# A change to a kernel

A Trainium2 kernel in Tile for eight cores. Each change is traced through the code before it is run; then its result is given, and at the end why.

## The inputs

From the reference program:

~~~python
D_MODEL = 1024
BATCH = 1
SEQ = 1024
DEPTH = 1
CHUNK = 64
D_MIX = D_MODEL
D_POOL = D_MIX // 2
POOL_WINDOWS = (2, 4, 8, 16)
N_POOL_GROUPS = len(POOL_WINDOWS)
POOL_GROUP = D_POOL // N_POOL_GROUPS
D_SGU = D_MIX - D_POOL
SGU_HEADS = 4
SGU_HEAD_DIM = D_SGU // SGU_HEADS
SGU_BLOCK = 128
D_IN = D_POOL + 2 * D_SGU
PEER_HEADS = 8
N_KEYS = 128
N_EXPERTS = N_KEYS * N_KEYS
PEER_TOPK = 16
D_QUERY = 256
D_HALF = D_QUERY // 2
PEER_TOKEN_BLOCK = 128
EPS = 1e-6
kernel_name = "hybrid_pool_sgu_peer_block"
_drawn_inputs = setup_float32
def setup_float32(seed: int = 0) -> dict:
    key = jax.random.key(0)
    ks = jax.random.split(key, 16)
    f32 = jnp.float32
    L, D = DEPTH, D_MODEL
    x = jax.random.normal(ks[0], (BATCH, SEQ, D), f32)
    norm1_g = 1.0 + 0.02 * jax.random.normal(ks[1], (L, D), f32)
    w_in = jax.random.normal(ks[2], (L, D, D_IN), f32) * D ** -0.5
    pool_w = jax.random.normal(ks[3], (L, N_POOL_GROUPS, POOL_GROUP, POOL_GROUP), f32) * POOL_GROUP ** -0.5
    pool_scale = 1.0 + 0.02 * jax.random.normal(ks[4], (L, D_POOL), f32)
    sgu_norm_g = 1.0 + 0.02 * jax.random.normal(ks[5], (L, D_SGU), f32)
    sgu_w = jax.random.normal(ks[6], (L, SGU_HEADS, SGU_BLOCK, SGU_BLOCK), f32) * SGU_BLOCK ** -0.5
    sgu_b = 1.0 + 0.02 * jax.random.normal(ks[7], (L, SGU_HEADS, SGU_BLOCK), f32)
    w_out = jax.random.normal(ks[8], (L, D_MIX, D), f32) * D_MIX ** -0.5
    norm2_g = 1.0 + 0.02 * jax.random.normal(ks[9], (L, D), f32)
    peer_wq = jax.random.normal(ks[10], (L, D, PEER_HEADS * D_QUERY), f32) * D ** -0.5
    peer_keys = jax.random.normal(ks[11], (L, 2, PEER_HEADS, N_KEYS, D_HALF), f32) * D_HALF ** -0.5
    peer_u = jax.random.normal(ks[12], (L, N_EXPERTS, D), f32) * D ** -0.5
    peer_v = jax.random.normal(ks[13], (L, N_EXPERTS, D), f32) * PEER_HEADS ** -0.5
    final_g = 1.0 + 0.02 * jax.random.normal(ks[14], (D,), f32)
    return {"x": x, "norm1_g": norm1_g, "w_in": w_in, "pool_w": pool_w,
            "pool_scale": pool_scale, "sgu_norm_g": sgu_norm_g, "sgu_w": sgu_w,
            "sgu_b": sgu_b, "w_out": w_out, "norm2_g": norm2_g, "peer_wq": peer_wq,
            "peer_keys": peer_keys, "peer_u": peer_u, "peer_v": peer_v,
            "final_g": final_g}
def setup_float32(seed=0):
    import zlib
    import numpy as np
    out = dict(_drawn_inputs(seed))
    spreads = {}
    factors = {'pool_scale': 11.663,
     'sgu_norm_g': 17.765,
     'sgu_b': 16.108,
     'norm2_g': 9.971,
     'final_g': 8.182}
    for name, (base, spread) in spreads.items():
        noise = np.random.default_rng([zlib.crc32(name.encode()), seed]).standard_normal(out[name].shape)
        drawn = base * np.exp(spread * noise) if base else spread * noise
        out[name] = __import__('jax').numpy.asarray(drawn.astype(out[name].dtype))
    for name, factor in factors.items():
        out[name] = (out[name] * factor).astype(out[name].dtype)
    return out
def setup_inputs():
    return {k: jnp.asarray(v).astype(jnp.bfloat16) for k, v in setup_float32(0).items()}
~~~

## The kernel

This version passes the check below. Parts that the changes do not touch are left out, as marked.

~~~python
from contextlib import ExitStack
import numpy as np
import ml_dtypes
import concourse.bass as bass
import concourse.tile as tile
from concourse import mybir
P = 128
ALL = [list(range(8))]
AF = mybir.ActivationFunctionType
OP = mybir.AluOpType
AX = mybir.AxisListType
F32 = mybir.dt.float32
BF = mybir.dt.bfloat16
I32 = mybir.dt.int32
NEG = -3.0e38
WINDOWS = (2, 4, 8, 16)
def input_shard_spec():
    c = ("core_a", "core_b", "hbm")
    return {"peer_wq": (None, None, c), "peer_keys": (None, None, c, None, None)}
def _bands():
    main = np.zeros((8, P, 4, P), np.float32)
    halo = np.zeros((8, 16, 4, 16), np.float32)
    for c in range(8):
        for g, w in enumerate(WINDOWS):
            for t in range(P):
                pos = c * P + t
                n = min(pos + 1, w)
                for s in range(t - n + 1, t + 1):
                    if s >= 0:
                        main[c, s, g, t] += 1.0 / n
                    else:
                        halo[c, 16 + s, g, t] += 1.0 / n
                main[c, t, g, t] -= 1.0
    b = ml_dtypes.bfloat16
    return main.reshape(8, P, 512).astype(b), halo.reshape(8, 16, 64).astype(b)
def kernel(tc: tile.TileContext, ins: dict, outs: list) -> None:
    nc = tc.nc
    out = outs[0]
    b16 = ml_dtypes.bfloat16
    x = ins["x"][0]
    w_in, w_out, wq = ins["w_in"][0], ins["w_out"][0], ins["peer_wq"][0]
    u_tab, v_tab = ins["peer_u"][0], ins["peer_v"][0]
    band_np, halo_np = _bands()
    band_d = nc.inline_tensor(band_np, name="band_c")
    bhalo_d = nc.inline_tensor(halo_np, name="bhalo_c")
    ident_d = nc.inline_tensor(np.eye(P, dtype=np.float32).astype(b16), name="ident_c")
    iota_i_d = nc.inline_tensor(np.tile(np.arange(P, dtype=np.int32), (P, 1)), name="iotai_c")
    TB, GT = 16, 32
    NS = 40
    ND = P - NS
    T2 = 0
    NU = ND - T2
    DD, XO = NU, NU - 64
    HN = ND - 80
    UB = 12
    iota_e_d = nc.inline_tensor(
        np.tile(np.repeat(np.arange(P, dtype=np.float32), TB), (P, 1)).astype(b16), name="iotae_c")
    sel_np = np.zeros((P, 8, P), np.float32)
    for s in range(8):
        for r in range(8):
            for a in range(16):
                sel_np[r * 16 + a, s, s * 16 + a] = 1.0
    sel_d = nc.inline_tensor(sel_np.reshape(P, 8 * P).astype(b16), name="sel_c")
    with (
        tc.sbuf_pool(name="mem", bufs=1) as mem,
        tc.psum_pool(name="ps", bufs=2) as pp,
    ):
        sizes = {F32: 4, I32: 4, BF: 2}
        cursor = {"E1": 152 * 1024, "L1": 168 * 1024, "G": 190 * 1024}
        limit = {"E1": 190 * 1024, "L1": 184 * 1024, "G": 212832}
        def at(off, shape, dt, name):
            return mem.tile(shape, dt, name=name, offset=off)
        def in_(region, shape, dt, name):
            n = int(np.prod(shape[1:])) * sizes[dt]
            off = cursor[region]
            cursor[region] = off + (n + 31) // 32 * 32
            assert cursor[region] <= limit[region], (region, name)
            return mem.tile(shape, dt, name=name, offset=off)
        x_own = in_("E1", [P, 1024], BF, "x_own")
        x_halo = in_("E1", [16, 1024], BF, "x_halo")
        ident = in_("G", [P, P], BF, "ident")
        w_in_s = at(114688, [P, 3, 8, 512], BF, "w_in_s")
        w_in_v = w_in.rearrange("(k p) (c n) -> p c k n", p=P, n=512)
        def load_w_in(c, k, n, eng=nc.sync):
            eng.dma_start(out=w_in_s[:, c, k:k + n, :], in_=w_in_v[:, c, k:k + n, :])
        vecs = in_("G", [24, P], BF, "vecs")
        load_w_in(2, 0, 2)
        load_w_in(2, 2, 2)
        nc.scalar.dma_start(out=ident[:], in_=ident_d[:, :])
        load_w_in(2, 4, 2, nc.scalar)
        nc.scalar.dma_start(out=vecs[0:8, :], in_=ins["norm1_g"][0].rearrange("(a b) -> a b", b=P))
        nc.scalar.dma_start(out=vecs[8:16, :], in_=ins["norm2_g"][0].rearrange("(a b) -> a b", b=P))
        nc.scalar.dma_start(out=vecs[16:20, :], in_=ins["pool_scale"][0].rearrange("(a b) -> a b", b=P))
        nc.scalar.dma_start(out=vecs[20:24, :], in_=ins["sgu_norm_g"][0].rearrange("(a b) -> a b", b=P))
        pid = nc.sync.partition_id()
        nc.sync.dma_start(out=x_own[:], in_=x[bass.ds(pid * P, P), :])
        nc.sync.dma_start(out=x_halo[:], in_=x[bass.ds((pid * P + 1008) % 1024, 16), :])
        load_w_in(2, 6, 2)
        sgu_w = in_("E1", [P, 4, P], BF, "sgu_w")
        nc.sync.dma_start(out=sgu_w[:], in_=ins["sgu_w"][0].rearrange("h (a r) j -> (h a) r j", r=4))
        for k in range(0, 8, 2):
            load_w_in(0, k, 2)
        band = in_("E1", [P, 512], BF, "band")
        bhalo = in_("E1", [P, 64], BF, "bhalo")
        nc.gpsimd.memset(bhalo[:], 0.0)
        nc.sync.dma_start(out=band[:], in_=band_d[bass.ds(pid, 1), :, :].rearrange("a p f -> (a p) f"))
        nc.sync.dma_start(out=bhalo[0:16, :], in_=bhalo_d[bass.ds(pid, 1), :, :].rearrange("a p f -> (a p) f"))
        pool_w = in_("E1", [P, 4, P], BF, "pool_w")
        nc.sync.dma_start(out=pool_w[:], in_=ins["pool_w"][0].rearrange("g c d -> c g d"))
        for k in range(0, 8, 2):
            load_w_in(1, k, 2)
        sgu_b = in_("E1", [P, 512], BF, "sgu_b")
        nc.sync.dma_start(
            out=sgu_b[:], in_=ins["sgu_b"][0].rearrange("h i -> (h i)").unsqueeze(0).to_broadcast([P, 512]))
        w_out_s = at(139264, [P, 8, 1024], BF, "w_out_s")
        w_out_v = w_out.rearrange("(k p) n -> p k n", p=P)
        for n, k, m in ((0, 0, 4), (0, 4, 4), (1, 0, 4), (1, 4, 2), (1, 6, 2)):
            nc.sync.dma_start(out=w_out_s[:, k:k + m, n * 512:(n + 1) * 512],
                              in_=w_out_v[:, k:k + m, n * 512:(n + 1) * 512])
        keys = at(106 * 1024, [P, 2, P], BF, "keys")
        nc.sync.dma_start(out=keys[:], in_=ins["peer_keys"][0, :, 0].rearrange("p k d -> k p d"))
        wq_s = at(96 * 1024, [P, 8, 256], BF, "wq_s")
        nc.sync.dma_start(out=wq_s[:], in_=wq.rearrange("(k p) n -> p k n", p=P))
        xs = in_("E1", [P, 1024], BF, "xs")
        u_v = u_tab.rearrange("(c i p) d -> c p i d", c=8, p=P)[bass.ds(pid, 1)].rearrange("c p i d -> (c p) i d")
        u_rows = u_tab.rearrange("(c e) d -> c e d", c=8)[bass.ds(pid, 1)].rearrange("c e d -> (c e) d")
        u_h = [at(16384 * n, [P, 8, 1024], BF, f"u_s{n}") for n in range(2)]
        iota_i = in_("G", [P, P], I32, "iota_i")
        EARLY = 4
        for i in range(0, EARLY, 2):
            nc.sync.dma_start(out=u_h[0][:, i:i + 2, :], in_=u_v[:, i:i + 2, :])
        nc.sync.dma_start(out=iota_i[:], in_=iota_i_d[:, :])
        nc.sync.dma_start(out=xs[64:P, :], in_=ins["norm2_g"][0].unsqueeze(0).to_broadcast([64, 1024]))
        mhalf = in_("G", [P, 1], F32, "mhalf")
        nc.gpsimd.memset(mhalf[:], -0.5)
        def rstd_of(ms, rows, nm, lo=0, eps=1e-6):
            r = in_("G", [P, 1], F32, nm + "_r")
            nc.gpsimd.tensor_scalar(r[lo:lo + rows, :], ms, eps, None, OP.add)
            nc.gpsimd.tensor_tensor(r[lo:lo + rows, :], r[lo:lo + rows, :], mhalf[lo:lo + rows, :], OP.pow)
            return r[lo:lo + rows, :]
        def keep_warm(n):
            for _ in range(n):
                pw = pp.tile([P, 512], F32, name="pw", tag="g")
                nc.tensor.matmul(pw[:], warm[:, 0:P], warm[:], start=True, stop=True)
        warm = in_("E1", [P, 512], BF, "warm")
        nc.vector.memset(warm[:], 0.0)
        wg = in_("E1", [P, 1], F32, "wg")
        nc.scalar.activation(wg[:], warm[:, 0:1], AF.Gelu_apprx_tanh)
        keep_warm(11)
        pt = pp.tile([P, 1024], BF, name="pt", tag="tr")
        nc.tensor.transpose(pt[:, 0:24], vecs[:], ident[0:24, 0:24])
        vcol = in_("G", [P, 24], F32, "vcol")
        nc.vector.tensor_copy(vcol[:], pt[:, 0:24])
        g1, g2, psc, gsg = vcol[:, 0:8], vcol[:, 8:16], vcol[:, 16:20], vcol[:, 20:24]
# ... lines 155 to 163 left out
        pt = pp.tile([P, 1024], BF, name="pt", tag="tr")
# ... lines 165 to 170 left out
        pt = pp.tile([P, 1024], BF, name="pt", tag="tr")
# ... lines 172 to 177 left out
        pa = pp.tile([P, 512], F32, name="pa", tag="a")
        pv = pp.tile([P, 512], F32, name="pv", tag="b")
        ph = pp.tile([P, 512], F32, name="ph", tag="b")
        pu = pp.tile([P, 512], F32, name="pu", tag="a")
# ... lines 182 to 187 left out
        pt = pp.tile([P, 1024], BF, name="pt", tag="tr")
# ... lines 189 to 202 left out
        pg = pp.tile([P, 512], F32, name="pg", tag="g")
# ... lines 204 to 217 left out
        pd = pp.tile([P, 512], F32, name="pd", tag="a")
# ... lines 219 to 226 left out
        py = pp.tile([P, 512], F32, name="py", tag="b")
# ... lines 228 to 233 left out
        uT = pp.tile([P, 1024], BF, name="pt", tag="tr")
# ... lines 235 to 239 left out
        ph0 = pp.tile([P, 512], F32, name="ph0", tag="a")
        ph1 = pp.tile([P, 512], F32, name="ph1", tag="b")
# ... lines 242 to 254 left out
        pts = [pp.tile([P, 1024], BF, name="pt", tag=tag) for tag in ("tr", "tr", "g")]
# ... lines 256 to 278 left out
        pt = pp.tile([P, 1024], BF, name="pt", tag="tr")
# ... lines 280 to 283 left out
        for p in range(2):
            pt = pp.tile([P, 1024], BF, name="pt", tag="tr")
# ... lines 286 to 290 left out
        for k2 in range(4):
            pk = pp.tile([P, 2, 256], F32, name="pk", tag="a" if k2 % 2 else "b")
# ... lines 293 to 299 left out
        def u_transpose(i):
            pt = pp.tile([P, 1024], BF, name="pt", tag="tr")
            for k in range(8):
                nc.tensor.transpose(pt[:, k * P:(k + 1) * P], u_h[i // 8][:, i % 8, k * P:(k + 1) * P], ident[:])
            eng = nc.scalar.copy if i % 3 else nc.vector.tensor_copy
            eng(uT_s[:, :, i * P:(i + 1) * P], pt[:].rearrange("p (k e) -> p k e", e=P))
# ... lines 306 to 317 left out
        def after_exchange(dst):
            nc.gpsimd.tensor_copy(dst, xall[0:1, 0:dst.shape[1], 0, 0:2])
# ... lines 320 to 334 left out
        for q4 in range(4):
            for i in range(2 + q4, min(EARLY, 3 + q4)):
                u_transpose(i)
            pq = pp.tile([P, 512], F32, name="pq", tag="a" if q4 % 2 else "b")
# ... lines 339 to 396 left out
        for lo, hi, sem in ((0, 2, 1), (2, 3, 4)):
            pt = pp.tile([P, 1024], BF, name="pt", tag="tr")
# ... lines 399 to 406 left out
        PZ = {}
        def u_block(b):
            i, hf = b // 2, b % 2
            pz = PZ[b] = pp.tile([P, 512], F32, name="pz", tag="a" if hf else "b")
            for k in range(8):
                nc.tensor.matmul(pz[:, 0:4 * NU], uT_s[:, k, i * P:(i + 1) * P],
                                 xall[:, hf * 4:hf * 4 + 4, k, 0:NU], start=k == 0, stop=k == 7)
        def u_act(b):
            i, hf = b // 2, b % 2
            nc.scalar.activation(act_h[i // 8][:, i % 8, hf * 4:hf * 4 + 4, :],
                                 PZ[b][:, 0:4 * NU].rearrange("p (r t) -> p r t", t=NU), AF.Gelu_apprx_tanh)
        for b in range(UB):
            u_block(b)
            u_act(b)
        order_stack = ExitStack()
        order_stack.enter_context(tc.manual_schedule())
        tasks, where = [], {}
        def task(name, eng, cost, deps=(), prio=0.0, fn=None, dma=None, need=None):
            tasks.append((prio, len(tasks), name, eng, cost, tuple(deps), fn, dma, need))
            where[name] = eng
        fin_at, clk = {}, dict(PE=0.0, DVE=0.0, ACT=0.0, POOL=0.0, SP=0.0)
        dma_busy = []
        def dma_end(ready, dur):
            for lo, hi in sorted(dma_busy):
                if ready + dur <= lo:
                    break
                ready = max(ready, hi)
            dma_busy.append((ready, ready + dur))
            return ready + dur
        U1 = 4 * NU * 8 * 0.000515
        VS = (32 - UB) * U1 + 6.0
        ST = 9.2
        NG = NS + T2
        ORDER = list(range(NG))
        TGT = {n: 3.0 + k * (VS + 5.5 * ST - 16.0) / NG for k, n in enumerate(ORDER)}
        idx = in_("G", [P, NG], I32, "idx")
        dots = in_("G", [P, NG], F32, "dots")
        act_s = in_("G", [P, NG], F32, "act_s")
        coef = in_("G", [P, NG], BF, "coef")
        ysp = pp.tile([P, 8, 64], F32, name="ysp", tag="tr")
        xr = [at(off * 1024, [P, 1024], BF, f"xr{off}") for off in (160, 180)]
        xq = [in_("G", [P, 1024], BF, "xq0"), in_("G", [P, 1024], BF, "xq1"),
              at(162 * 1024, [P, 1024], BF, "xq2"), at(12 * 1024, [P, 1024], BF, "xq3")]
        for x4 in xq:
            nc.gpsimd.memset(x4[:], 0.0)
        TMP = (184, 186, 188)
        slots = {"u": [(off, 0.0) for off in (14, 174, 176, 178, 184, 186)], "v": [(off, 0.0) for off in (28, 30, 164, 166, 182, 188)]}
        row, retired = {}, set()
        def take(kind, n):
            slots[kind].sort(key=lambda a: a[1])
            off = slots[kind].pop(0)[0]
            row[kind, n] = (at(off * 1024, [P, 1024], BF, f"{kind}r{n}"), off)
            return row[kind, n][0]
        def release(kind, n, when):
            off = row[kind, n][1]
            if off in TMP and when > VS - 14.0:
                retired.add(off)
            else:
                slots[kind].append((off, when))
        def slot_time(kind):
            def need():
                return min((w for _, w in slots[kind]), default=None)
            return need
        def retire_idle():
            for kind in slots:
                for s in list(slots[kind]):
                    if s[0] in TMP:
                        slots[kind].remove(s)
                        retired.add(s[0])
        def tmp_free():
            return 0.0 if len(retired) == 3 else None
        def fetch_x(k):
            if k < NG:
                n = ORDER[k]
                nc.sync.dma_start(out=xq[k % 4][:].rearrange("(q r) d -> q r d", r=32)[:, 0, :],
                                  in_=xs_d[n + XO:n + XO + 1, :].to_broadcast([4, 1024]))
        def gather(kind, n, tab):
            def fn():
                nc.gpsimd.indirect_dma_start(take(kind, n)[:], None, tab,
                                             bass.IndirectOffsetOnAxis(idx[:, n:n + 1], 0))
            return fn
        by_dve = set()
        def spread(k):
            if k < NG:
                nc.vector.stream_shuffle(xr[k % 2][:].bitcast(F32), xq[k % 4][:].bitcast(F32), [0] * 32)
                fetch_x(k + 4)
        def product(k, n):
            def fn():
                ug, x_n = row["u", n][0], xr[k % 2]
                spread(k + 1)
                if clk["ACT"] > clk["DVE"] + 2.5:
                    by_dve.add(n)
                    nc.vector.scalar_tensor_tensor(ug[:], ug[:], 1.0, x_n[:], OP.mult, OP.mult,
                                                   accum_out=dots[:, n:n + 1])
                    return 1.85
                nc.vector.tensor_tensor(ug[:], ug[:], x_n[:], OP.mult)
            return fn
        def total(n):
            def fn():
                e, ug = slice(n, n + 1), row["u", n][0]
                if n not in by_dve:
                    nc.scalar.activation(ug[:], ug[:], AF.Copy, accum_out=dots[:, e])
                nc.scalar.activation(act_s[:, e], dots[:, e], AF.Gelu_apprx_tanh)
                return 0.15 if n in by_dve else 1.2
            return fn
        def weight(n):
            def fn():
                nc.vector.tensor_tensor(coef[:, n:n + 1], act_s[:, n:n + 1], lT[:, 2, DD + n:DD + n + 1], OP.mult)
            return fn
        def combine(n):
            def fn():
                vr, c = row["v", n][0], n - T2
                for k in range(8):
                    nc.tensor.matmul(ysp[:, k, c:c + 1], vr[:, k * P:(k + 1) * P], coef[:, n:n + 1],
                                     start=True, stop=True)
            return fn
        def make_idx():
            nc.vector.scalar_tensor_tensor(idx[:], lT[:, 0, DD:P], 128.0, lT[:, 1, DD:P], OP.mult, OP.add)
            for k in range(4):
                nc.vector.tensor_copy(xq[k][0:1, 0:2], lT[0:1, 0, 0:2])
                fetch_x(k)
        fin_at["gl"], where["gl"] = 2.3, "SP"
        task("idx", "DVE", 0.4, (), -9.0, make_idx)
        task("x0", "DVE", 0.61, ("idx", "h00"), 1.5, lambda: spread(0))
        for k, n in enumerate(ORDER):
            tg = TGT[n]
            task(f"gu{n}", "POOL", 0.96, ("idx",), tg - 5.0, gather("u", n, u_tab), (0.65, 0.8, 1.5),
                 slot_time("u"))
            prev = (f"tk{ORDER[k - 1]}",) if k else ("x0",)
            task(f"tk{n}", "DVE", 1.23, (f"gu{n}",) + prev, tg, product(k, n))
            task(f"ac{n}", "ACT", 1.2, (f"tk{n}",), tg, total(n))
            task(f"cf{n}", "DVE", 0.07, (f"ac{n}", "gl"), -5.0, weight(n))
            if n >= T2:
                task(f"gv{n}", "POOL", 0.96, ("idx",), tg + 0.5, gather("v", n, v_tab), (0.65, 0.8, 1.5),
                     slot_time("v"))
                task(f"d{n}", "PE", 0.205, (f"cf{n}", f"gv{n}"), 50.0, combine(n))
        def load(dst, src):
            def fn():
                nc.sync.dma_start(out=dst, in_=src)
            return fn
        for k, (nm, dst, src, dur) in enumerate(
                [(f"lv{i}", v_s[:, i:i + 2, :], v_v[:, i:i + 2, :], 1.59) for i in (10, 12, 14)]
                + [("lsel", sel[:].rearrange("p a b -> p (a b)"), sel_d[:, :], 0.8),
                   ("lfg", fg[:], ins["final_g"][:].unsqueeze(0).to_broadcast([P, 1024]), 0.8)]):
            task(nm, "SP", 0.4, (f"tk{ORDER[k + 1]}",), 0.0, load(dst, src), (0.9, dur, 1.5))
        for b in range(UB, 32):
            deps = [f"U{b - 1}"] if b > UB else []
            if b - 4 >= UB:
                deps.append(f"A{b - 4}")
            task(f"U{b}", "PE", U1, deps, 1000.0 + b, lambda b=b: u_block(b))
            task(f"A{b}", "ACT", 0.38, (f"U{b}",), -8.0, lambda b=b: u_act(b))
        AB, Gs, PG = {}, {}, {}
        gfree = [0.0, 0.0]
        def g_time():
            return min(gfree) if gfree else None
        def g_time2():
            return max(gfree) if len(gfree) == 2 else None
        def g_pop():
            gfree.remove(min(gfree))
        def hots(g, part):
            def fn():
                if part == 0:
                    base = 144 if g in (1, 3) else 152
                    AB[g] = (at(base * 1024, [P, P, TB], BF, f"A{g}"),
                             at((base + 4) * 1024, [P, P, TB], BF, f"B{g}"))
                m = min(TB, ND - g * TB)
                src = lT[:, part, g * TB:g * TB + m].unsqueeze(1).to_broadcast([P, P, m])
                if part < 2:
                    nc.vector.tensor_tensor(AB[g][part][:, :, 0:m], iota_e[:, :, 0:m], src, OP.is_equal)
                else:
                    A = AB[g][0]
                    nc.vector.tensor_tensor(A[:, :, 0:m], A[:, :, 0:m], src, OP.mult)
            return fn
        def sums(g, q):
            def fn():
                A, B = AB[g]
                c, o = g // 2, g % 2 * TB
                if o == 0 and q == 0:
                    Gs[c] = Gsb[c] if c < 2 else at(96 * 1024, [P, 8, 16, TB + HN], BF, "Gs2")
                g_pop()
                PG[g, q] = pp.tile([P, 4, P], F32, name="pgm", tag="g")
                for t in range(4):
                    nc.tensor.matmul(PG[g, q][:, t, :], B[:, :, q * 4 + t], A[:, :, q * 4 + t],
                                     start=True, stop=True)
            return fn
        def sums_out(g, q):
            def fn():
                o = g % 2 * TB + q * 4
                nc.scalar.copy(Gs[g // 2][:].rearrange("p s i t -> p (s i) t")[:, :, o:o + 4],
                               PG[g, q][:].rearrange("p t f -> p f t"))
                gfree.append(clk["ACT"] + 1.0)
            return fn
        QS = (4,) * 5 + (HN // 4,)
        G_AT = (3.0, 6.5, 13.0, 17.0, VS + 8.0, VS + 18.0)
        user = {}
        for g in range(6):
            buf = 144 if g in (1, 3) else 152
            wait = [f"so{user[buf]},{q}" for q in range(4)] if buf in user else []
            user[buf] = g
            cost = 0.07 + 1.07 * min(TB, ND - g * TB) / TB
            task(f"h{g}0", "DVE", cost, wait, G_AT[g], hots(g, 0))
            task(f"h{g}1", "DVE", cost, [f"h{g}0"], G_AT[g] + 0.1, hots(g, 1))
            task(f"h{g}2", "DVE", cost, [f"h{g}1", "gl"], G_AT[g] + 0.2, hots(g, 2))
            for q in range(QS[g]):
                deps = [f"h{g}2", f"h{g}1"] + ([f"s{g},{q - 1}"] if q else [])
                if g in (4, 5):
                    deps.append("send0")
                task(f"s{g},{q}", "PE", 0.266, deps, 10.0 + g, sums(g, q), None, g_time)
                task(f"so{g},{q}", "ACT", 0.48, [f"s{g},{q}"], -3.0, sums_out(g, q))
        block = {"cc": cc, "sems": sems}
        def send_gates(c):
            def fn():
                ccn, sem = block["cc"], block["sems"][(2, 3, 0)[c]]
                inc = ccn.remote_dma_broadcast_einops(
                    Gr[c][:].rearrange("p r i t -> p r (i t)"), Gs[c][:].rearrange("p s i t -> p s (i t)"),
                    remote_sem=sem, rearrange="R p S f -> S p R f")
                ccn.wait_inc(sem, inc, acquire=[Gr[c][:]])
            return fn
        for c in range(3):
            deps = [f"so{g},{q}" for g in (2 * c, 2 * c + 1) for q in range(QS[g])]
            if c == 2:
                deps.append("swap")
            task(f"send{c}", "POOL", 0.06, deps, -6.0, send_gates(c), (0.9, 2.92 if c < 2 else 2.2, 0.5))
        late = {}
        def swap():
            cc_stack.close()
            Gr.append(at(32 * 1024, [P, 8, 16, TB + HN], BF, "Gr2"))
# ... lines 634 to 644 left out
            slots["v"] += [(46, now)]
        task("swap", "POOL", 0.3, ["A31", "send0", "send1"], -7.0, swap)
        W, Y, YS = {}, {}, {}
        FIRST = (0, 16, 32, 48, 80, 64)
        CUT = (slice(0, 512), slice(512, 768), slice(768, 1024))
        def weigh(s, n):
            def fn():
                m = HN if s == 4 else 16
                if n == 0:
                    W[s] = at((144 + 4 * (s % 2)) * 1024, [P, 16, 8, m], BF, f"W{s}")
                c, o = FIRST[s] // GT, FIRST[s] % GT
                isl = slice(n * 8, (n + 1) * 8)
                nc.vector.tensor_tensor(
                    W[s][:, isl, :, :], act_h[n][:, :, :, FIRST[s]:FIRST[s] + m],
                    Gr[c][:, :, isl, o:o + m].rearrange("p r i t -> p i r t"), OP.mult)
            return fn
        def wrow(s, i):
            return W[s][:, i].rearrange("p r t -> p (r t)")
        def v_block(s, qd):
            def fn():
                if s == 4:
                    if qd == 0:
                        Y[s] = [pp.tile([P, 4, 8 * HN], F32, name=f"yh{n}", tag="ab"[n]) for n in range(2)]
                    for k in (2 * qd, 2 * qd + 1):
                        for i in range(16):
                            nc.tensor.matmul(Y[s][k // 4][:, k % 4, :], v_s[:, i, k * P:(k + 1) * P], wrow(s, i),
                                             start=i == 0, stop=i == 15)
                    return
                if qd == 0:
                    Y[s] = [pp.tile([P, 512], F32, name="y0", tag="a"), pp.tile([P, 512], F32, name="y1", tag="b")]
                if (s, qd) == (5, 6):
                    Y[s].append(pp.tile([P, 512], F32, name="y2", tag="b"))
                if s < 5:
                    work = [(i, n) for i in range(qd * 4, qd * 4 + 4) for n in range(2)]
                else:
                    work = [(i, max(qd // 2 - 1, 0)) for i in
                            (range(qd * 4, qd * 4 + 4) if qd < 4 else range(qd % 2 * 8, qd % 2 * 8 + 8))]
                for i, n in work:
                    sl = CUT[n] if s == 5 else slice(n * 512, (n + 1) * 512)
                    nc.tensor.matmul(Y[s][n][:, 0:sl.stop - sl.start], wrow(s, i), v_s[:, i, sl],
                                     start=i == 0, stop=i == 15)
            return fn
        def y_out(s, n):
            def fn():
                if s == 4:
                    if n == 0:
                        YS[s] = at(186 * 1024, [P, 8, 8, HN], BF, "Ys4")
                    nc.scalar.copy(
                        YS[s][:, :, n * 4:n * 4 + 4, :].rearrange("p r k t -> p k r t"),
                        Y[s][n][:].rearrange("p k (r t) -> p k r t", t=HN))
                    return
                if n == 0:
                    YS[s] = at((186 + 2 * (s % 2)) * 1024, [P, 1024], BF, f"Ys{s}")
                sl = CUT[n] if s == 5 else slice(n * 512, (n + 1) * 512)
                nc.scalar.copy(YS[s][:, sl], Y[s][n][:, 0:sl.stop - sl.start])
            return fn
        def send_y(s, n=None):
            def fn():
                ccn = block["cc"]
                if n is None:
                    dst, src, sem = late["Yr"][s][:], YS[s][:], block["sems"][1 + s]
                else:
                    dst, src = late["Yr5"][n][:], YS[5][:, CUT[n]]
                    sem = block["sems"][(6, 11, 13)[n]]
                how = "R (S a) d -> S (R a) d"
                if s == 4:
                    src, how = src.rearrange("p r k t -> p r (k t)"), "R p S f -> S p R f"
                inc = ccn.remote_dma_broadcast_einops(dst, src, remote_sem=sem, rearrange=how)
                ccn.wait_inc(sem, inc, acquire=[dst])
            return fn
        for s in range(6):
            if True:
                for n in range(2):
                    deps = [f"send{s // 2}", f"A{15 if n == 0 and UB < 16 else 31}" if n or UB < 16 else "A16"]
                    if s >= 2:
                        deps.append(f"V{s - 2},3")
                    else:
                        deps += [f"so3,{q}" for q in range(4)]
                    if n:
                        deps.append(f"w{s}0")
                    task(f"w{s}{n}", "DVE", 0.07 + 0.54 * HN / 16 if s == 4 else 0.61, deps, VS + (s if s < 5 else 4.5) * ST - (12.0 if s == 4 else 7.0) + 3 * n, weigh(s, n))
            for qd in range(8 if s == 5 else 4):
                deps = ["U31" if (s, qd) == (0, 0) else f"V{s},{qd - 1}" if qd else f"V{s - 1},3"]
                if True:
                    deps.append(f"w{s}0")
                    if qd >= 2 or s == 4:
                        deps.append(f"w{s}1")
                if qd == 0 and s >= 2:
                    deps += [f"yo{s - 2},0", f"yo{s - 2},1"]
                task(f"V{s},{qd}", "PE", 32 * 8 * HN * 0.000515 if s == 4 else 1.054 if s == 5 else 2.107, deps, 2000.0 + s * 4 + qd, v_block(s, qd))
            for n in range(2 + s // 5):
                deps = [f"V{s},{3 if s < 4 else n * 2 + 1 if s == 4 else n * 2 + 3}"] + ([f"sy{s - 2}"] if s >= 2 else [])
                task(f"yo{s},{n}", "ACT", 0.3 if s == 4 else 0.48 if s < 5 or n == 0 else 0.27, deps, -4.0 + n * 0.1, y_out(s, n), None, tmp_free)
            if s < 5:
                task(f"sy{s}", "POOL", 0.06, [f"yo{s},0", f"yo{s},1", "swap"], -6.0, send_y(s), (0.9, 0.37 if s == 4 else 0.73, 0.5))
            else:
                for n in range(3):
                    task(f"sy5{n}", "POOL", 0.06, [f"yo5,{n}"], -6.0, send_y(5, n), (0.9, 0.18 if n else 0.37, 0.5))
        F = {}
        ROWS = {0: slice(0, 32), 1: slice(32, 64), 2: slice(64, 128)}
        LAST = slice(64, 96)
        def q_mats(q):
            def fn():
                if q == 2:
                    f0 = pp.tile([P, 1024], BF, name="pt", tag="tr")
                    for k in range(8):
                        nc.tensor.transpose(f0[:, k * P:(k + 1) * P], F["yT"][:, k, :], ident[:])
                    F[q] = (f0[:, 0:512], f0[:, 512:1024])
                    return
                for _ in range(2):
                    g_pop()
                F[q] = tuple(pp.tile([P, 512], F32, name=f"f{n}", tag="g") for n in range(2))
                for e in (2 * q, 2 * q + 1):
                    for n, f in enumerate(F[q]):
                        nc.tensor.matmul(f[:], sel[:, e, :], late["Yr"][e][:, n * 512:(n + 1) * 512],
                                         start=e == 2 * q, stop=e == 2 * q + 1)
            return fn
        def p_split(n):
            def fn():
                if n == 0:
                    F["hi"] = at(156 * 1024, [P, 1024], BF, "h_hi")
                    nc.scalar.copy(F["hi"][:], h_s[:])
                else:
                    F["lo"] = at(158 * 1024, [P, 1024], BF, "h_lo")
                    nc.vector.tensor_tensor(F["lo"][:], h_s[:], F["hi"][:], OP.subtract)
            return fn
        def p_start(n):
            def fn():
                if n == 0:
                    for _ in range(2):
                        g_pop()
                    F[5] = tuple(pp.tile([P, 512], F32, name=f"f{m}", tag="gga"[m])[:, 0:c.stop - c.start]
                                 for m, c in enumerate(CUT))
                for part in ("hi", "lo"):
                    nc.tensor.matmul(F[5][n], ident[:], F[part][:, CUT[n]], start=part == "hi", stop=False)
            return fn
        def p_mats(n):
            def fn():
                nc.tensor.matmul(F[5][n], sel[:, 4, :], late["Yr5"][n][:], start=False, stop=True)
            return fn
        def p_square(n):
            def fn():
                if n == 0:
                    F["fs", 5] = in_("G", [P, 3], F32, "fs5")
                    F["fj", 5] = at(184 * 1024, [P, 1024], BF, "fj5")
                sl = CUT[n]
                nc.scalar.activation(F["fj", 5][LAST, sl], F[5][n][LAST, :], AF.Square, scale=1.0 / 32,
                                     accum_out=F["fs", 5][LAST, n:n + 1])
            return fn
        def p_gain(n):
            def fn():
                if n == 0:
                    F["hg"] = at(152 * 1024, [P, 1024], F32, "hg")
                sl = CUT[n]
                nc.vector.tensor_tensor(F["hg"][LAST, sl], F[5][n][LAST, :], fg[LAST, sl], OP.mult)
            return fn
        def p_scale(n):
            def fn():
                if n == 0:
                    F["fin"] = at(144 * 1024, [P, 1024], BF, "fin5")
                    nc.vector.tensor_scalar(F["fin"][LAST, 0:640], F["hg"][LAST, 0:640], F["r3", 5], None, OP.mult)
                else:
                    nc.scalar.activation(F["fin"][LAST, 640:1024], F["hg"][LAST, 640:1024], AF.Copy,
                                         scale=F["r3", 5])
            return fn
        def p_share():
            sem = block["sems"][12]
            inc = block["cc"].remote_dma_broadcast_einops(
                late["fall"][64:80, :, :], F["fin"][64:80, :], remote_sem=sem, repeat="R p f -> S p R f")
            block["cc"].wait_inc(sem, inc, acquire=[late["fall"][64:80, :, :]])
        def p_store():
            nc.sync.dma_start(out=out[0].rearrange("(r p) d -> p r d", r=8)[64:80, :, :],
                              in_=late["fall"][64:80, :, :])
        def y_turn(part):
            def fn():
                if part == 0:
                    F["yT"] = at(146 * 1024, [P, 8, P], BF, "yT")
                    nc.vector.memset(F["yT"][:], 0.0)
                else:
                    nc.vector.tensor_copy(F["yT"][:, :, ND:P], ysp[:, :, 0:NS])
            return fn
        def y_sum():
            with nc.allow_low_precision("rounded as the other tokens' sums"):
                nc.vector.tensor_reduce(F["yT"][:, :, 80:ND],
                                        late["Yr"][4].rearrange("p r (k t) -> p k t r", t=HN), AX.X, OP.add)
        def q_add(q, n):
            def fn():
                rows, sl = ROWS[q], slice(n * 512, (n + 1) * 512)
                nc.vector.tensor_tensor(h_s[rows, sl], F[q][n][rows, :], h_s[rows, sl], OP.add)
                if q < 2:
                    gfree.append(clk["DVE"] + 0.8)
            return fn
        def q_square(q, n):
            def fn():
                rows, sl = ROWS[q], slice(n * 512, (n + 1) * 512)
                if n == 0:
                    F["fs", q] = in_("G", [P, 2], F32, f"fs{q}")
                    F["fj", q] = at(184 * 1024, [P, 1024], BF, f"fj{q}")
                nc.scalar.activation(F["fj", q][rows, sl], h_s[rows, sl], AF.Square, scale=1.0 / 32,
                                     accum_out=F["fs", q][rows, n:n + 1])
            return fn
        def q_eps(q):
            def fn():
                rows = ROWS.get(q, LAST)
                F["ft", q] = in_("G", [P, 1], F32, f"ft{q}")
                nc.vector.tensor_scalar(F["ft", q][rows, :], F["fs", q][rows, 0:1], 1e-6, None, OP.add)
            return fn
        def p_eps(n):
            def fn():
                if n == 0:
                    F["ft", 5] = in_("G", [P, 1], F32, "ft5")
                nc.gpsimd.tensor_scalar(F["ft", 5][LAST, :], F["fs", 5][LAST, n:n + 1],
                                        F["ft", 5][LAST, :] if n else 1e-6, None, OP.add)
            return fn
        def q_rstd(q):
            def fn():
                rows = ROWS.get(q, LAST)
                n = 2 if q == 5 else 1
                F["r3", q] = rstd_of(F["fs", q][rows, n:n + 1], rows.stop - rows.start, f"nf{q}", lo=rows.start,
                                     eps=F["ft", q][rows, :])
            return fn
        def q_scale(q):
            def fn():
                rows = ROWS[q]
                nc.vector.scalar_tensor_tensor(fin[rows, :], h_s[rows, :], F["r3", q], fg[rows, :],
                                               OP.mult, OP.mult)
            return fn
        PUB = {0: ROWS[0], 1: ROWS[1], 2: slice(80, 96), 3: slice(96, 128)}
        def q_share(q):
            def fn():
                rows, sem = PUB[q], block["sems"][7 + q]
                inc = block["cc"].remote_dma_broadcast_einops(
                    late["fall"][rows, :, :], fin[rows, :], remote_sem=sem, repeat="R p f -> S p R f")
                block["cc"].wait_inc(sem, inc, acquire=[late["fall"][rows, :, :]])
            return fn
        def q_store(q):
            def fn():
                rows = PUB[q]
                eng = nc.scalar if q == 3 else nc.sync
                eng.dma_start(out=out[0].rearrange("(r p) d -> p r d", r=8)[rows, :, :],
                              in_=late["fall"][rows, :, :])
            return fn
        for q in range(3):
            tq = VS + ST * (2 * q + 2 if q < 2 else 4.5) + 4
            if q == 2:
                task("yz", "DVE", 0.6, ["V2,3"], tq, y_turn(0))
                task("ys", "DVE", 0.65, ["yz", "sy4"], 60.0, y_sum)
                task("yt", "DVE", 0.4, ["yz"] + [f"d{n}" for n in range(T2, NG)], 60.0, y_turn(1))
                task("fm2", "PE", 0.53, ["ys", "yt"], 60.0, q_mats(2))
            else:
                task(f"fm{q}", "PE", 1.06, [f"sy{2 * q}", f"sy{2 * q + 1}"], 60.0, q_mats(q), None, g_time2)
            for n in range(2):
                task(f"fa{q}{n}", "DVE", 0.61, [f"fm{q}"], tq, q_add(q, n))
                task(f"fq{q}{n}", "ACT", 0.62, [f"fa{q}{n}"] + ([f"fq{q}0"] if n else []), tq, q_square(q, n), None,
                     tmp_free)
            task(f"fe{q}", "DVE", 0.08, [f"fq{q}0"], tq, q_eps(q))
            task(f"fr{q}", "POOL", 0.75, [f"fq{q}1", f"fe{q}"], -5.0, q_rstd(q))
            task(f"fo{q}", "DVE", 1.2, [f"fr{q}"], tq, q_scale(q))
            for r in (2, 3) if q == 2 else (q,):
                m = 0.5 if r == 2 else 1.0
                task(f"fb{r}", "POOL", 0.06, [f"fo{q}", "swap" if q else f"gv{NG - 1}"], -5.0, q_share(r),
                     (0.9, 1.46 * m, 0.5))
                task(f"fx{r}", "SP", 0.4, [f"fb{r}"] + (["fx2"] if r == 3 else []), 0.0, q_store(r),
                     (0.9, 1.57 * m, 1.5))
        task("ps0", "ACT", 0.95, ["w50", "w51"] + [f"so5,{q}" for q in range(QS[5])], 500.0, p_split(0))
        task("ps1", "DVE", 1.2, ["ps0"], 500.0, p_split(1))
        for n in range(3):
            task(f"pm{n}", "PE", 0.27 if n else 0.53, ["ps1", "V5,7"] + (["pm0"] if n else []), 60.0 + n,
                 p_start(n), None, None if n else g_time2)
        for n in range(3):
            m = 0.5 if n else 1.0
            task(f"pl{n}", "PE", 0.27 * m, [f"pm{n}", f"sy5{n}"], 59.0, p_mats(n))
            task(f"pq{n}", "ACT", 0.1 + 0.52 * m, [f"pl{n}"], 60.0, p_square(n), None, tmp_free)
            task(f"pg{n}", "DVE", 0.07 + 0.54 * m, [f"pl{n}", f"pq{n}"], 60.0, p_gain(n))
            if n < 2:
                task(f"pe{n}", "POOL", 0.3, [f"pq{n}"] + (["pe0"] if n else []), 0.0, p_eps(n))
        task("pr", "POOL", 0.75, ["pq2", "pe1"], 60.0, q_rstd(5))
        task("po0", "DVE", 0.45, ["pr", "pg0", "pg1", "pg2", "V4,3"], 60.0, p_scale(0))
        task("po1", "ACT", 0.45, ["pr", "po0"], 60.0, p_scale(1))
        task("pb", "POOL", 0.06, ["po0", "po1"], 60.0, p_share, (0.9, 0.73, 1.2))
        task("px", "SP", 0.4, ["pb"], 60.0, p_store, (0.9, 0.8, 1.5))
        left = sorted(tasks)
        while left:
            best = None
            for eng in clk:
                opts = []
                for t in left:
                    if t[3] != eng or any(d not in fin_at for d in t[5]):
                        continue
                    start = clk[eng]
                    for d in t[5]:
                        same = where[d] == eng
                        slack = 0.07 if same else 0.2
                        if eng == "PE" and not same:
                            slack = {"d": 3.0, "s": 2.0, "f": 0.6}.get(t[2][0], 0.3)
                            if t[2][0] == "d" and int(t[2][1:]) >= NG - 8:
                                slack = 1.5
                        start = max(start, fin_at[d] + slack)
                    if t[8]:
                        when = t[8]()
                        if when is None:
                            continue
                        start = max(start, when)
                    opts.append((start, t))
                if opts:
                    lo = min(o[0] for o in opts)
                    pick = next(o for o in opts if o[0] <= lo + 0.08)
                    if best is None or pick[0] < best[0]:
                        best = pick
            assert best, [t[2] for t in left]
            start, t = best
            left.remove(t)
            eng = t[3]
            clk[eng] = start + t[4]
            cost = t[6]()
            if cost:
                clk[eng] = start + cost
            done = clk[eng]
            if t[7]:
                pre, dur, post = t[7]
                done = dma_end(done + pre, dur) + post
            fin_at[t[2]] = done
            if t[2][:2] == "ac":
                release("u", int(t[2][2:]), done)
            if t[2][0] == "d":
                release("v", int(t[2][1:]), done)
        cc_stack.close()
        order_stack.close()
~~~

## The check

Each version is built for the chip and then run in the instruction-level simulator with its race detector on. The run must end, and the outputs must be finite and agree with the reference within bounds. A version can fail by a data race, a semaphore race, a deadlock, NaN or inf, wrong values, a read of memory that it has not written, or a refusal by the build. The simulator fills memory that was never written with NaN and refuses most reads of bytes that still belong to an earlier tile. Tile gives a tile its slot at its first write; tiles of one tag take their slots in the order in which the code first writes them, while other ready work may be reordered; a deadlock over slots is found when the kernel is built.

## Change 1, to the kernel above

~~~diff
--- before.py
+++ after.py
@@ -46,13 +46,13 @@
     ident_d = nc.inline_tensor(np.eye(P, dtype=np.float32).astype(b16), name="ident_c")
     iota_i_d = nc.inline_tensor(np.tile(np.arange(P, dtype=np.int32), (P, 1)), name="iotai_c")
     TB, GT = 16, 32
-    NS = 40
+    NS = 36
     ND = P - NS
     T2 = 0
     NU = ND - T2
     DD, XO = NU, NU - 64
     HN = ND - 80
-    UB = 12
+    UB = 11
     iota_e_d = nc.inline_tensor(
         np.tile(np.repeat(np.arange(P, dtype=np.float32), TB), (P, 1)).astype(b16), name="iotae_c")
     sel_np = np.zeros((P, 8, P), np.float32)
@@ -525,7 +525,7 @@
             for k in range(4):
                 nc.vector.tensor_copy(xq[k][0:1, 0:2], lT[0:1, 0, 0:2])
                 fetch_x(k)
-        fin_at["gl"], where["gl"] = 2.3, "SP"
+        fin_at["gl"], where["gl"] = 1.7, "SP"
         task("idx", "DVE", 0.4, (), -9.0, make_idx)
         task("x0", "DVE", 0.61, ("idx", "h00"), 1.5, lambda: spread(0))
         for k, n in enumerate(ORDER):
@@ -818,7 +818,7 @@
         def y_turn(part):
             def fn():
                 if part == 0:
-                    F["yT"] = at(146 * 1024, [P, 8, P], BF, "yT")
+                    F["yT"] = at(60 * 1024, [P, 8, P], BF, "yT")
                     nc.vector.memset(F["yT"][:], 0.0)
                 else:
                     nc.vector.tensor_copy(F["yT"][:, :, ND:P], ysp[:, :, 0:NS])
@@ -887,7 +887,7 @@
         for q in range(3):
             tq = VS + ST * (2 * q + 2 if q < 2 else 4.5) + 4
             if q == 2:
-                task("yz", "DVE", 0.6, ["V2,3"], tq, y_turn(0))
+                task("yz", "DVE", 0.6, ["V0,3", "swap"], tq, y_turn(0))
                 task("ys", "DVE", 0.65, ["yz", "sy4"], 60.0, y_sum)
                 task("yt", "DVE", 0.4, ["yz"] + [f"d{n}" for n in range(T2, NG)], 60.0, y_turn(1))
                 task("fm2", "PE", 0.53, ["ys", "yt"], 60.0, q_mats(2))
~~~

### Trace

1. The hunks, in order.
 - `NS` 40→36 gives ND = NU = DD = 92, XO = 28, HN = 12, NG = 36. It touches the `pz`, `idx`, `act_h`, `Gs2`, `Gr2`, `W4`, `Y[4]`, `Ys4` and `yT` shapes or slices.
 - `UB` 12→11 moves block 11 into the manual schedule.
 - `fin_at["gl"]` 2.3→1.7 changes the time model.
 - `yT` moves from 146 KiB to 60 KiB.
 - `yz` depends on `V0,3` and `swap` instead of `V2,3`.

2. Do the PSUM shapes still fit a bank? `pz[:, 0:4 * NU]` is 368 fp32, or 1472 bytes. `Y[4]` is 4×96 fp32, or 1536 bytes. The Trainium skill gives a bank 2048 bytes. `ysp` takes columns 0..35 of 64. Each of these fits.

3. Token indexing of the gather path: n = 0 reads `xs_d` row 28 and `lT` column 92; n = 35 reads row 63 and column 127. 64 + 28 = 92, so row and column name the same token. `combine` writes `ysp` column n, and `yT[:, :, 92:128]` takes `ysp[:, :, 0:36]`: both are 36 wide. `y_sum` fills 80:92 and the memset supplies 0:80. All 128 columns are written before `fm2`, which depends on `ys` and `yt`.

4. Dense groups: g = 5 has m = min(16, 92 − 80) = 12, and `QS[5]` = 3. Trip q = 0 uses one-hot columns 0..3, q = 2 uses 8..11. `sums_out` writes o = 16, 20, 24, ending at 28, which is TB + HN. `weigh(4)` reads `act_h` 80:92 and `Gr[2]` 16:28; `weigh(5)` reads 64:80 and 0:16. No column is left unwritten or out of range. `send2` and `ps0` build their dependencies from `QS[5]`, so the third quarter is waited for.

5. Is there an overlap at 144 KiB? `W4` is 16·8·12·2 = 3072 bytes, 144..147 KiB. The old `yT` at 146 KiB would have overlapped it by 1 KiB, and the move removes this. `W2` is last read by `V2,3`, on which `w40` depends. `fin5` at 144 KiB follows `V4,3` through `po0`. `Ys4` is 1536 bytes inside its 2 KiB at 186 KiB.

6. What owns 60..62 KiB? `yT` is 8·128·2 = 2048 bytes. `yz` waits for `swap`, which waits for `A31`, so every `u_block` read of `uT_s` has been issued by then. Part of `swap` is left out, as is the placing of `uT_s`; the late buffers `Yr`, `Yr5` and `fall` have no printed offsets. The printed tiles near it are `Gr2`, now 8·16·28·2 = 7168 bytes at 32..39 KiB, and the added slot at 46..48 KiB. Neither reaches 60 KiB. Freedom of 60 KiB, and of 38..39 KiB for the grown `Gr2`, cannot be fully closed from print.

7. Other grown buffers: `Gs2` is 96..103 KiB, and g = 4, 5 wait for `send0`; `keys` starts at 106 KiB. Each half of `act_h` grows from at least 11264 to 11776 bytes (8·8·92·2); its offset is left out. In region G, `idx`, `dots` and `act_s` go from 160 to 144 bytes and round to 160; `coef` rounds to 96 either way. That region's sum is unchanged.

8. Does odd `UB` break the pz rotation? Blocks 0..10 run before the manual schedule, each followed by its `u_act`. Block 11 takes tag "a", reusing block 7's slot; 12 takes "b" from block 8; 14 takes block 10's slot, already read by `u_act(10)`. U15 takes block 11's slot and depends on `A11`; U31 depends on `A27`. In `combine` and `sums` nothing uses these tags. No cycle appears.

9. Could the greedy order stall? U1 = 1.516, VS = 37.8, so retirement starts after 23.8. TMP slots released after that retire; earlier idle ones rest on `retire_idle`, whose call is not printed. Four u and five v slots remain outside TMP. `gl` = 1.7 only reorders `h*2` and `cf*` relative to other work; the data waits on `lT` are generated by Tile, not by this number.

10. Does the earlier `yz` harm `fm2`? `yT` is written by DVE alone (`yz`, `ys`, `yt`), and PE reads it once. `f0` takes the "tr" slot beside `ysp`. `q_add(2)` adds zeros to rows 64..79 from the memset columns, so `p_split` may read `h_s` on either side of it with the same values.

11. Weighing: no printed line yields a fault. The riskiest new access is the `yT` memset at 60 KiB; the `"swap"` dependency together with `A31` closes it against the `u_block` reads. The residue is an unseen overlap there or at 38 KiB, which could show as a slot deadlock. The forecast is a pass.

Verdict before the run: it passes the check (chance of passing: 71 in 100).

### Result

The version passed the check.

## Why change 1 passed

A near version deadlocked:

~~~text
concourse.bass_interp.DeadlockException: Deadlock detected!
Tile W4_2073 (needed by I-2074, InstTensorTensor from kernel.py::657) is waiting for a slot of tag 'offset=147456 bytes=3072 bufs=1 align_bytes=32' of pool 'mem' (bufs=1); live tiles on the bytes of that tag's free slots: yT_2021.
If tiles on the same bytes must be live at the same time, give one of them other bytes, for example with offset= or a larger ring window.
Core 0, ins I-2098, InstTensorTensor from kernel.py::514 deadlocked waiting for instruction I-2074, InstTensorTensor from kernel.py::657 to start in instruction I-2098
[cut]
~~~

From that version to this one:

~~~diff
--- before.py
+++ after.py
@@ -53,5 +53,5 @@
     DD, XO = NU, NU - 64
     HN = ND - 80
-    UB = 12
+    UB = 11
     iota_e_d = nc.inline_tensor(
         np.tile(np.repeat(np.arange(P, dtype=np.float32), TB), (P, 1)).astype(b16), name="iotae_c")
@@ -526,5 +526,5 @@
                 nc.vector.tensor_copy(xq[k][0:1, 0:2], lT[0:1, 0, 0:2])
                 fetch_x(k)
-        fin_at["gl"], where["gl"] = 2.3, "SP"
+        fin_at["gl"], where["gl"] = 1.7, "SP"
         task("idx", "DVE", 0.4, (), -9.0, make_idx)
         task("x0", "DVE", 0.61, ("idx", "h00"), 1.5, lambda: spread(0))
@@ -819,5 +819,5 @@
             def fn():
                 if part == 0:
-                    F["yT"] = at(146 * 1024, [P, 8, P], BF, "yT")
+                    F["yT"] = at(60 * 1024, [P, 8, P], BF, "yT")
                     nc.vector.memset(F["yT"][:], 0.0)
                 else:
@@ -888,5 +888,5 @@
             tq = VS + ST * (2 * q + 2 if q < 2 else 4.5) + 4
             if q == 2:
-                task("yz", "DVE", 0.6, ["V2,3"], tq, y_turn(0))
+                task("yz", "DVE", 0.6, ["V0,3", "swap"], tq, y_turn(0))
                 task("ys", "DVE", 0.65, ["yz", "sy4"], 60.0, y_sum)
                 task("yt", "DVE", 0.4, ["yz"] + [f"d{n}" for n in range(T2, NG)], 60.0, y_turn(1))
~~~

The tightest place is the boundary between `W4` and `yT`. With `NS = 36`, HN is 12, so `W4` takes 16·8·12·2 = 3072 bytes from 147456 and ends at 150528. In the near version `at(146 * 1024, ...)` put `yT` at 149504 to 151552, an overlap of 1024 bytes. The message names exactly this: `W4_2073`, 3072 bytes at offset 147456, blocked by live `yT_2021`.

The block never ends. `yT` stays live until its reader `fm2`, which needs `ys`, then `sy4`, `yo4,*`, the V4 tasks, and `w40`, the first write of `W4`. The rule, from the message: a tile gets its bytes only when the live tile on them is released. `I-2098` waiting for `I-2074` is likely DVE work queued behind it.

In the kernel before the change HN was 8, so `W4` took 2048 bytes and ended at 149504, where `yT` began.

Here `at(60 * 1024, ...)` puts `yT` at 61440 to 63488, clear of `W4`. `["V0,3", "swap"]` places its first write after `A31`, `send0` and `send1` in the order of the code. The owner of those bytes before and after is not fully printed; the pass shows no conflict in this build. The near version's deadlock arises while building, so no program reached a chip.

The trace in hindsight. The forecast was right. Step 5 decided it: 3072 bytes, 144 to 147 KiB, and a 1 KiB overlap that the move removes. It left out the release cycle from `fm2` back to `w40` that makes the overlap a deadlock.

Step 9 is false in "only reorders": the model clocks also choose the instruction form in `product`, through `clk["ACT"] > clk["DVE"] + 2.5`, and affect slot retirement in `release`.

Steps 6, 7 and 9 rested on left-out lines: the owners of 60 KiB, the bytes behind `Gr2`, the offset of `act_h`, the call of `retire_idle`. The run settles these for this build. Step 11 closes the 60 KiB access only against the `u_block` reads and keeps the residue that step 6 had left open.

To carry over. When a size constant grows a tile placed at a fixed offset, recompute its end against every tile live on the following bytes. If that neighbour is written first and its last reader depends on the grown tile, an overlap is a deadlock.
